# A change to a kernel

A Trainium2 kernel in raw Bass. Each change is traced through the code before it is run; then its result is given, and at the end why.

## The inputs

From the reference program:

~~~python
D_MODEL = 1024
BATCH = 1
SEQ = 256
DEPTH = 1
HEAD_DIM = 64
A_HEADS = 8
DIL_PATTERNS = ((128, 1), (512, 4), (2048, 16))
DIL_BLOCK = 128
B_HEADS = 8
B_KV_HEADS = 2
B_GROUP = B_HEADS // B_KV_HEADS
CMP_LEN = 32
CMP_STRIDE = 16
CMP_HIDDEN = 128
SEL_BLOCK = 64
SEL_TOPN = 16
SEL_Q_CHUNK = 64
CMP_OVERLAP = (1.0, 2.0, 2.0, 2.0, 1.0)
WIN_LEN = 512
WIN_BLOCK = 128
N_BRANCH = 3
REL_BUCKETS = 32
REL_MAX_DIST = 2048
N_HEADS_TOTAL = A_HEADS + B_HEADS
FFN_HIDDEN = ((-(-8 * D_MODEL // 3)) + 255) // 256 * 256
RMS_EPS = 1e-6
A_WIDTH = A_HEADS * HEAD_DIM
B_WIDTH = B_HEADS * HEAD_DIM
KV_WIDTH = B_KV_HEADS * HEAD_DIM
GATE_WIDTH = B_HEADS * N_BRANCH
IN_SPLITS = (A_WIDTH, A_WIDTH, A_WIDTH, B_WIDTH, KV_WIDTH, KV_WIDTH, KV_WIDTH, KV_WIDTH, KV_WIDTH, KV_WIDTH, GATE_WIDTH)
IN_WIDTH = sum(IN_SPLITS)
SCALE = HEAD_DIM ** -0.5
DEPTH_2 = 2
GRID_W = 64
CTX_LEN = 256
ATT_HEADS = 8
ATT_HEAD_DIM = 64
ATT_QK_DIM = ATT_HEADS * 2 * ATT_HEAD_DIM
Q_BLOCK = 128
def setup_inputs(seed=0):
    out = dict(first_inputs(seed))
    for name, value in second_inputs(seed + 1).items():
        if name != "x":
            out[name + "_2"] = value
    return out
def setup_inputs(seed=0):
    import zlib
    import numpy as np
    out = dict(_drawn_inputs(seed))
    spreads = {}
    factors = {'norm1_g': 6.628,
     'rel_bias': 3.438,
     'cmp_k_b1': 8.0,
     'cmp_v_b1': 8.0,
     'norm2_g': 3.781,
     'norm_f_g': 2.703,
     'norm_mix_g_2': 3.022,
     'conv_b_2': 8.0,
     'ssd_d_2': 8.0,
     'ssd_norm_g_2': 5.019,
     'lambda_q1_2': 3.237,
     'lambda_k1_2': 8.0,
     'lambda_q2_2': 6.235,
     'lambda_k2_2': 7.09,
     'attn_subln_g_2': 6.591}
    for name, (base, spread) in spreads.items():
        noise = np.random.default_rng([zlib.crc32(name.encode()), seed]).standard_normal(out[name].shape)
        drawn = base * np.exp(spread * noise) if base else spread * noise
        out[name] = jnp.asarray(drawn.astype(out[name].dtype))
    for name, factor in factors.items():
        out[name] = (out[name] * factor).astype(out[name].dtype)
    return out
~~~

## The kernel

This version passes the check below. Parts that the changes do not touch are left out, as marked.

~~~python
import math
from contextlib import ExitStack
import numpy as np
import concourse.bass as bass
from concourse import mybir
S = 256
T = 512
D = 1024
P = 128
KC = D // P
HD = 64
NEG = -1.0e30
# ... lines 13 to 27 left out
LINE = 383
C_ID, C_UP, C_LO, C_ONE, C_PERM = 0, 128, 256, 384, 512
C_COS, C_SIN, C_CMP, C_SEL = 640, 896, 1152, 1182
C_END = 1184
PARAM_ROWS = {
# ... lines 33 to 44 left out
ADA = {"ffn1": (0, 0, 8), "down1": (0, 8, 4), "f10": (1, 0, 8), "f20": (1, 8, 4)}
FWD = [2, 3, 0, 1]
BWD = [3, 2, 1, 0]
# ... lines 48 to 63 stand in the diff
    parts = []
    for i, ch in enumerate(YORDER[l]):
        for d, order in enumerate((FWD, BWD)):
# ... lines 67 to 89 left out
    for qt in range(2):
# ... lines 91 to 101 left out
def span(at, n):
    return slice(at, at + n)
def chunked(w):
    return w.rearrange("(c p) n -> p c n", p=P)
def weight_tiles(a):
# ... lines 107 to 110 left out
    def col(key, w, at, n=P, k0=0, k1=KC):
# ... lines 112 to 121 left out
        elif x in ("c0", "c1"):
            two(x, w1, 2048 + 64 * int(x[1]), 2176 + 64 * int(x[1]))
        elif x in ("B01a", "B01b", "B23a", "B23b"):
            r = {"B01a": 0, "B01b": 1, "B23a": 2, "B23b": 3}[x]
            two(x, w1, 1536 + 64 * r, 1792 + 64 * r)
        elif x in ("Bka", "Bkb", "Bva", "Bvb"):
# ... lines 128 to 131 left out
    for i in range(2):
        for t in range(4):
            at = (4 * i + t) * P
# ... lines 135 to 183 left out
def build(nc, a, out):
# ... lines 185 to 187 left out
    AX = mybir.AxisListType
# ... lines 189 to 199 left out
    with ctx:
        def sb(name, shape):
            return ctx.enter_context(nc.sbuf_tensor(name, shape, fp32))
        def sem(name):
            return ctx.enter_context(nc.semaphore(name))
# ... lines 205 to 208 left out
        TMP = sb("TMP", [P, 13000])
        cst = sb("cst", [P, C_END])
        prmT = sb("prmT", [P, 6, P])
# ... lines 212 to 214 left out
        small = sb("small", [P, 64])
# ... lines 216 to 218 left out
        PSA = ctx.enter_context(nc.psum_tensor("ps", [P, 8, 512], fp32))
        PS = [PSA[:, b, :] for b in range(8)]
        ident = cst[:, C_ID:C_ID + P]
# ... lines 222 to 224 left out
        def carve(region, *shapes):
            at, views = 0, []
            for shape in shapes:
                n = int(np.prod(shape))
                v = region[:, at:at + n]
                if len(shape) > 1:
                    names = "abcd"[:len(shape)]
                    v = v.rearrange(f"p ({' '.join(names)}) -> p {' '.join(names)}",
                                    **{x: k for x, k in zip(names[1:], shape[1:])})
                views.append(v)
                at += n
            assert at <= region.shape[1], (at, region.shape)
            return views
# ... lines 238 to 246 stand in the diff
        yz, attT, mT = carve(BIG, (16, T), (KC, T), (KC, T))
        csb, ec, zs = carve(BIG[:, 8192:], (4, 2, 4, P), (4, 4, P), (2, 2, T))
        hid2, = carve(BIG, (FFC, T))
        (tabs, ssq, xs, xc, xcd, cbm, btm, mt, H, ysq) = carve(
# ... lines 251 to 258 left out
        slot_full = [sem(f"slot_full{s}") for s in range(SLOTS)]
        slot_used = [sem(f"slot_used{s}") for s in range(SLOTS)]
        phase_done = sem("phase_done")
        in_x, in_c, in_rows, in_w = [sem(f"in_x{t}") for t in range(2)], sem("in_c"), sem("in_rows"), sem("in_w")
        in_ctx, in_id, in_n1, in_line = sem("in_ctx"), sem("in_ident"), sem("in_norm1"), sem("in_lines")
        in_small = sem("in_small")
        set_s, set_z = sem("set_small"), sem("set_zeroed")
        g1_t, g1_e = sem("gain1_transposed"), sem("gain1_kept")
# ... lines 267 to 273 stand in the diff
        n_sq, n_sum, n_ms, n_rt, n_x = (sem(f"norm_{x}") for x in ("squares", "sum", "mean", "root", "scaled"))
        u_sc, u_mx, u_ex, u_pn, u_tp, u_pt, u_pv, u_out = (
            {k: sem(f"{k}_{x}") for k in ("att",)}
            for x in ("scores", "max", "exp", "prob", "probT", "probTs", "value", "kept_out"))
        kept = {k: sem(f"{k}_kept") for k in ("att",)}
        ada_kept, ada_cols, ada_added = sem("ada_rows_kept"), sem("ada_columns"), sem("ada_added")
        ssd_sum, ssd_ms, ssd_rt = sem("ssd_norm_sum"), sem("ssd_norm_mean"), sem("ssd_norm_root")
        g_mid, g_free = sem("gemm_activated"), sem("gemm_free")
        rot, rot_read, roped, o_sq, o_ms, o_rt, o_nm, o_tr, o_kept, m_sig, m_free, m_done = (
            sem(f"att_{x}")
            for x in ("rotated", "rotation_read", "roped", "squares", "mean", "root", "normed", "transposed", "ready",
                      "gates", "gates_free", "merged"))
        dt_pe, dt_act, dt_dve, cs_out = sem("dt_pe"), sem("dt_act"), sem("dt_dve"), sem("cs_out")
        names = ("center", "conv", "xs", "gated", "tr", "btm", "xc", "xcd", "cbm", "states", "h", "skip",
                 "below", "mexp", "mready", "eexp", "ec", "ychunk", "y1", "ysq", "acc")
        ssd = {(l, x): sem(f"ssd{l}_{x}") for l in range(2) for x in names}
        csb_in = [sem(f"cs_broadcast{ch}") for ch in range(4)]
        out_t, out_e, out_d = sem("out_transposed"), sem("out_copied"), sem("out_stored")
# ... lines 292 to 294 left out
        g_before, at = {}, 0
# ... lines 296 to 304 left out
        def kept_of(x):
            return (p_added, int(x[1]) + 1) if x in ("c0", "c1") else (p_kept, by_act.index(x) + 1)
        def values_until(s):
            return sum(1 for u in STEPS[:s + 1] if u[0] != "C")
        def job_of(s):
# ... lines 310 to 315 stand in the diff
        def end(eng):
            eng.drain()
            eng.sem_inc(phase_done, 1)
# ... lines 319 to 321 left out
        def flat(v):
            return v.rearrange("p a b -> p (a b)")
# ... lines 324 to 333 left out
        def _(sp):
            for t in range(2):
                sp.dma_start(xin[:, t, :], a["x"][0, t * P:(t + 1) * P, :]).then_inc(in_x[t], 16)
            for n, (key, parts) in enumerate(tiles):
# ... lines 338 to 340 left out
                for where, ap in parts:
                    if where is None:
                        dst = wide_slot(s)
                    else:
                        c0, k, col0, m = where[0:4]
# ... lines 346 to 353 left out
        def _(pool):
            pool.dma_start(onehot[0:32, :], a["onehot"]).then_inc(in_line, 16)
            pool.dma_start(small[0:32, 32:48], a["rel_bias"]).then_inc(in_line, 16)
            pool.dma_start(lines_c, a["lines"]).then_inc(in_line, 16)
# ... lines 358 to 378 left out
            pool.wait_ge(line_sb, 1)
            pool.dma_start(line_dram[:, :], lines_b).then_inc(line_out, 16)
            for d, x in enumerate("kv"):
                pool.dma_start(w1c[64 * d:64 * d + 64, :, :], a[f"cmp_{x}_w1"][0].rearrange("l d h -> d l h"))\
                    .then_inc(in_w, 16)
                pool.dma_start(w2c[:, d, :], a[f"cmp_{x}_w2"][0]).then_inc(in_w, 16)
# ... lines 385 to 390 stand in the diff
                row(f"cwB{l}", a["conv_w_2"][l, 3:5].rearrange("k (r p) -> (k r) p", p=P))
                row(f"cb{l}", vec(a["conv_b_2"][l]))
            for l in range(2):
                for d, x in enumerate("fb"):
# ... lines 395 to 400 left out
            for k, x in enumerate(("q1", "k1", "q2", "k2")):
                pool.dma_start(lamv[:, k, :], a[f"lambda_{x}_2"].rearrange("(o l) d -> o (l d)", o=1)
                               .to_broadcast([P, P])).then_inc(in_small, 16)
            for l in range(2):
# ... lines 405 to 422 left out
                for g in range(NG):
                    for i, ch in enumerate(order):
                        for k, (place, d, _) in enumerate(parts):
                            if place == i:
# ... lines 427 to 429 left out
                                nc.gpsimd.tensor_tensor(e, e, xs[:, 3, ch * P:(ch + 1) * P].unsqueeze(1)
                                                        .to_broadcast([P, 4, P]), ALU.mult).then_inc(ssd[l, "ec"], 1)
# ... lines 432 to 434 left out
                    for t in range(2):
# ... lines 436 to 440 left out
                        nc.gpsimd.tensor_tensor(ssq[:, 0:nt], (ysq[:, 0, 0:nt] if g == 0 else ssq[:, 0:nt]),
                                                ysq[:, t, 0:nt], ALU.add).then_inc(ssd[l, "acc"], 1)
        @block.scalar
        def _(act):
            A = nc.scalar.activation
            def copy(dst, src):
                return A(dst, src, ACT.Copy)
# ... lines 448 to 454 left out
            def shifted(name, l, which, n):
                squares(name, n)
                k = NORMS.index(name)
                for c in range(KC):
                    act.wait_ge(n_x, 8 * k + c + 1)
                    for m, lo, hi in segments(n):
                        A(xnT[:, c, lo:hi], xnT[:, c, lo:hi], ACT.Identity, bias=modc[:, l, 24 * which + c, m:m + 1])
                end(act)
            act.dma_start(cst[:, C_ID:C_ID + P], a["const"][:, C_ID:C_ID + P]).then_inc(in_id, 16)
# ... lines 464 to 478 stand in the diff
                  scale=prmT[:, 0, c:c + 1]).then_inc(x_e[1], 1)
            def keep(x):
                act.wait_ge(p_done, ends.index(x) + 1)
                b = PS[on_bank(x)]
                if x[0] == "A" and x[2] == "k":
                    i = int(x[1])
                    if i >= 2:
                        act.wait_ge(s_sc, max(s for s, u in enumerate(STEPS) if u[0] == f"A{i - 2}") + 1)
                    last = copy(flat(qkA[:, i % 2, :, :]), b)
                elif x[0] == "A":
                    i = int(x[1])
                    if i >= 2:
                        act.wait_ge(s_pv, values_until(max(s for s, u in enumerate(STEPS) if u[0] == f"A{i - 2}")))
# ... lines 492 to 500 left out
                elif x == "mlp":
                    kb, vb = (prmT[:, 0, span(PARAM_ROWS[n][1], 1)] for n in ("kb1", "vb1"))
                    A(flat(hidk), b[:, 0:30], ACT.Gelu_apprx_tanh, bias=kb)
                    act.wait_ge(set_z, 1)
# ... lines 505 to 519 left out
            def fill(s, part):
                for x in FILL.get(s, ((), ()))[part]:
                    if x in by_act:
                        keep(x)
            def turned(s):
# ... lines 525 to 556 stand in the diff
            A(cact[:, :, 0:2], prmT[:, 0, 96:112].rearrange("p (m c) -> p c m", m=2), ACT.Silu)
            act.wait_ge(in_small, 16 * 13)
            A(small[0:64, 2:4], small[0:64, 2:4], ACT.Exp)
            act.wait_ge(set_s, 1)
            A(small[:, 12:16], small[:, 8:12], ACT.Exp).then_inc(set_s, 1)
# ... lines 562 to 577 left out
            for l in range(2):
# ... lines 579 to 609 left out
                def decays(g, i):
# ... lines 611 to 615 left out
                    for d in range(2):
                        for h in range(4):
                            last = A(mt[:, (2 * c + d) % 4, h, :], csb[:, ch, d, h, :], ACT.Relu, scale=-1.0,
                                     bias=tabs[:, 2, ch, span(g * 4 + 32 * d + h, 1)])
# ... lines 620 to 700 left out
                def prob_t(s):
                    nk = us[s][3]
# ... lines 703 to 714 left out
                for s, (h, qt, k0, nk) in enumerate(us):
# ... lines 716 to 719 left out
                    for c in range(2):
                        A(Pa[:, s % 2, c, 0:nk], PS[b + c][:, 0:nk], ACT.Exp, bias=cola[:, s % 4, c:c + 1],
                          accum_out=cola[:, s % 4, 2 + c:3 + c]).then_inc(u_ex["att"], 1)
# ... lines 723 to 771 left out
        def _(pe):
            mm = nc.tensor.matmul
# ... lines 774 to 817 left out
            def ada(ph, i):
                if ph in ADA:
                    l, first, n = ADA[ph]
# ... lines 821 to 824 left out
            def norm(name, n):
                k = NORMS.index(name)
                begin(pe, name)
                for c in range(KC):
                    pe.wait_ge(n_sq, 8 * k + c + 1)
# ... lines 830 to 837 stand in the diff
            for t in range(2):
                pe.wait_ge(x_sc[t], 1)
                for c in range(KC):
# ... lines 841 to 849 stand in the diff
            def free_bank(x):
                n = ends.index(x)
                if n >= 2:
                    evicted(ends[n - 2])
            def piece(x):
# ... lines 855 to 858 left out
                at = S if x in LAST_OF else 0
                if x in tiles_named and x not in ("Bg", "Bva", "Bvb") and not (x[0] == "A" and x[2] == "v"):
# ... lines 861 to 880 left out
                elif x[0] == "h":
                    pe.wait_ge(in_ctx, 16)
# ... lines 883 to 886 left out
                else:
# ... lines 888 to 890 left out
                    last = nc.tensor.transpose(b[:, 0:k], rows[0:k, g, :], ident[0:k, 0:k])
                if x == end_of:
                    pe.drain()
                    pe.sem_inc(p_done, 1)
# ... lines 895 to 982 stand in the diff
                begin(pe, ph)
                b = g_before[ph]
                n = len(keys_of(0))
# ... lines 986 to 1001 left out
            for l in range(2):
# ... lines 1003 to 1021 left out
                def turned(g):
                    R("xs", 4 * g + 4)
                    if g:
                        R("h", 3 * g)
                    for ch in range(4):
                        last = nc.tensor.transpose(PS[6][:, ch * P:(ch + 1) * P], xs[:, 2, ch * P:(ch + 1) * P], ident)
                    last.then_inc(ssd[l, "tr"], 1)
                    for ch in range(n_ch):
                        last = mm(PS[7][:, ch * P:(ch + 1) * P], xs[:, 2, ch * P:(ch + 1) * P],
                                  xs[:, 3, ch * P:(ch + 1) * P], start=True, stop=True)
                    last.then_inc(ssd[l, "tr"], 1)
                    if g:
                        R("xcd", 3 * g)
                        R("xc", g)
                    for ch in range(4):
                        for t in range(2):
                            last = nc.tensor.transpose(PS[4 + ch // 2][:, (ch % 2) * S + t * P:(ch % 2) * S + (t + 1) * P],
                                                       xs[:, t, ch * P:(ch + 1) * P], ident)
                    last.then_inc(ssd[l, "tr"], 1)
# ... lines 1041 to 1053 left out
                def outputs(g, i):
# ... lines 1055 to 1063 left out
                    for pair in range(2):
                        terms = []
# ... lines 1066 to 1135 left out
                def pieces(h):
# ... lines 1137 to 1156 left out
                    for t in range(4):
# ... lines 1158 to 1160 left out
                        if t == 1:
                            pe.wait_ge(kept["att"], 24 * l + 3 * h + 2)
                            for n in range(2):
                                turned = mm(PS[5][:, n * S:(n + 1) * S], cst[:, C_PERM:C_PERM + P], qk[:, h % 2, n, 0:S],
# ... lines 1165 to 1169 left out
                def scores(s):
                    h, qt, k0, nk = us[s]
                    if qt == 0:
                        pe.wait_ge(roped, 8 * l + h + 1)
                    if s >= 2:
                        pe.wait_ge(u_ex["att"], 64 * l + 2 * (s - 1))
                    for c in range(2):
                        last = mm(PS[2 * (s % 2) + c][:, 0:nk], qk[64 * c:64 * c + 64, h % 2, 0, qt * P:(qt + 1) * P],
                                  qk[64 * c:64 * c + 64, h % 2, 1, k0:k0 + nk], start=True, stop=True)
                    last.then_inc(u_sc["att"], 1)
                def turn(s):
                    nk = us[s][3]
                    pe.wait_ge(u_pn["att"], 32 * l + s + 1)
                    if s:
                        pe.wait_ge(u_pt["att"], 32 * l + s)
                    for kb in range(nk // P):
                        last = nc.tensor.transpose(PS[6][:, kb * P:(kb + 1) * P], Pa[:, s % 2, 0, kb * P:(kb + 1) * P], ident)
                    last.then_inc(u_tp["att"], 1)
                def values(s):
                    h, qt, k0, nk = us[s]
                    pe.wait_ge(u_pt["att"], 32 * l + s + 1)
                    if qt == 0:
                        pe.wait_ge(kept["att"], 24 * l + 3 * h + 3)
                    if s:
                        pe.wait_ge(u_out["att"], 32 * l + s)
                    for kb in range(nk // P):
                        last = mm(PS[7][:, qt * P:(qt + 1) * P], PTa[:, s % 2, kb * P:(kb + 1) * P],
                                  va[:, h % 2, k0 // P + kb, :], start=kb == 0, stop=kb == nk // P - 1)
                    last.then_inc(u_pv["att"], 1)
# ... lines 1199 to 1273 left out
        def _(dve):
# ... lines 1275 to 1278 left out
            def norm(name, n, gain):
# ... lines 1280 to 1282 left out
                V.tensor_scalar(rb[:, 0:n], PS[0][:, 0:n], 1.0 / D, EPS, ALU.mult, ALU.add).then_inc(n_ms, 1)
# ... lines 1284 to 1292 left out
            def ada(ph, i):
                if ph in ADA:
                    l, first, n = ADA[ph]
                    if 0 < i <= n:
                        u = first + i - 1
                        dve.wait_ge(ada_cols, 12 * l + u + 1)
                        V.tensor_tensor(modc[:, l, 4 * u:4 * u + 4, :],
                                        PS[2][:, 8 * (u % 2):8 * (u % 2) + 8].rearrange("p (t m) -> p t m", m=2),
                                        prmT[:, 1, 48 * l + 4 * u:48 * l + 4 * u + 4].unsqueeze(2).to_broadcast([P, 4, 2]),
                                        ALU.add).then_inc(ada_added, 1)
                    if i < n:
                        u = first + i
                        made(dve, ("ada", l, u, 3))
                        if 12 * l + u >= 2:
# ... lines 1307 to 1318 stand in the diff
                    .then_inc(x_ms[t], 1)
            for t in range(2):
                dve.wait_ge(x_rt[t], 1)
                V.reciprocal(small[:, 52 + t:53 + t], small[:, 50 + t:51 + t])
                dve.drain()
                V.tensor_scalar(xw[:, t, :], xin[:, t, :], small[:, 52 + t:53 + t], None, ALU.mult).then_inc(x_sc[t], 1)
            dve.wait_ge(g1_e, 1)
            dve.wait_ge(x_t[1], 1)
# ... lines 1327 to 1332 stand in the diff
                dve.wait_ge(p_done, ends.index(x) + 1)
                raw = PS[on_bank(x)][:, 0:S].rearrange("p (n l) -> p l n", l=16)
                for half in range(2):
# ... lines 1336 to 1406 stand in the diff
                    weighted(s - 1)
                if s in FILL:
                    for part in FILL[s]:
# ... lines 1410 to 1417 stand in the diff
            for k in range(2):
                V.tensor_tensor(flat(lamt[:, 2 * k:2 * k + 2, :]), lamv[:, 2 * k, :], lamv[:, 2 * k + 1, :], ALU.mult)
            dve.drain()
            V.tensor_reduce(small[:, 8:12], lamt[:, :, :], AX.X, ALU.add).then_inc(set_s, 1)
# ... lines 1422 to 1432 left out
            def residual(ph, times, n, n_tok, gate, l=0):
                begin(dve, ph)
                for i in range(times):
                    for t in range(n):
                        made(dve, last_key(ph, i, n, t))
                        for m, lo, hi in segments(n_tok):
                            h = hT[:, span(i * n + t, 1), lo:hi]
                            ps = PS[4 + t][:, lo:hi].unsqueeze(1)
# ... lines 1441 to 1464 left out
            for l in range(2):
# ... lines 1466 to 1531 left out
                def carried(g, step):
                    R("states", 3 * g + step + 1)
                    ps = PS[6 + step % 2][:, :].rearrange("p (d c) -> p d c", d=2)
# ... lines 1535 to 1725 left out
~~~

## The check

Each version is built for the chip and then run in the instruction-level simulator with its race detector on. The run must end, and the outputs must be finite and agree with the reference within bounds. A version can fail by a data race, a semaphore race, a deadlock, NaN or inf, wrong values, a read of memory that it has not written, or a refusal by the build. The simulator fills memory that was never written with NaN and refuses most reads of bytes that still belong to an earlier tile. The race detector takes semaphore waits and drains, with what follows from them, as order. Queue order serves between TensorE's matmuls and transposes, except in the row-tile case below; on another engine it does not order a compute instruction's write after an earlier compute instruction's read, whatever the distance. It also counts as data races, when nothing orders them, two engines on one PSUM bank and 32-partition quadrant, reads included; two matmuls from different row tiles of one tiling mode into one bank and quadrant; and two Pool instructions in which different Q7 cores both read or both write the same 16 partitions, the cores being counted from each operand's start partition. A wait on an engine's compute instruction covers its earlier compute instructions. Most reads of SBUF or PSUM bytes last written under another tensor's name are refused, padding included.

## Change 1, to the kernel above

~~~diff
--- before.py
+++ after.py
@@ -48,16 +48,14 @@
 FRONT = ("x0", "x1", "B", "C", "z0", "z1")
 YORDER = ([2, 3, 0, 1], [0, 1])
 JOBS = ["A0", "B0", "A1", "B1", "A2", "B2", "A3", "B3"]
-STEPS = [("A0", 1), ("A0", 0), ("C", 0), ("C", 1)]
+STEPS = [("A0",), ("C",)]
 for _j in JOBS[1:]:
-    STEPS += ([(_j, 1), (_j, 0)] if _j[0] == "A" else
-              [(_j, 1, "sel"), (_j, 1, "win"), (_j, 0, "sel"), (_j, 0, "win")])
+    STEPS += [(_j,)] if _j[0] == "A" else [(_j, 1), (_j, 0)]
 FIRST = ("A0q", "A0k", "A0v", "par0", "pos")
-FILL = {0: (("c0",), ("c1",)), 1: (("B01a", "B01b"), ("B23a", "B23b", "mlp", "Bka", "Bkb", "cmp")),
-        2: (("Bva",), ("Bvb",)), 3: (("Bg",), ("A1q",)), 4: ((), ("A1k",)), 5: ((), ("A1v",)),
-        6: (("h0",), ("h1",)), 7: (("h2",), ("h3",)), 8: ((), ("A2q",)), 9: ((), ("A2k",)), 10: ((), ("A2v",)),
-        11: (("h4",), ("h5",)), 12: (("h6",), ("h7",)), 13: (("par1",), ("par2",)), 14: ((), ("A3q",)),
-        15: ((), ("A3k",)), 16: ((), ("A3v",)), 17: ((), ("par3",)), 18: ((), ("par4",)), 19: ((), ("par5",))}
+FILL = {0: (("c0", "c1"), ("B01a", "B01b", "B23a", "B23b", "mlp", "Bka", "Bkb", "cmp")), 1: (("Bva",), ("Bvb", "Bg")),
+        2: (("A1q",), ("A1k",)), 3: (("A1v",), ()), 4: (("A2q",), ()), 5: (("A2k",), ("h0",)), 6: (("A2v",), ("h1",)),
+        7: (("A3q",), ()), 8: (("A3k",), ("h2",)), 9: (("A3v",), ("h3",)), 10: (("h4", "h5"), ("par1",)),
+        11: (("h6", "h7"), ("par2",)), 12: (("par3", "par4"), ("par5",))}
 PIECES = list(FIRST) + [x for k in sorted(FILL) for part in FILL[k] for x in part]
 LAST_OF = {"A0k": "A0q", "A1k": "A1q", "A2k": "A2q", "A3k": "A3q", "B01b": "B01a", "B23b": "B23a", "Bkb": "Bka", "Bvb": "Bva"}
 def state_parts(l):
@@ -238,9 +236,10 @@
         mix1, biasraw, xin, w1c, rows, posrow, lamv, lamt = carve(
             BIG, (KC, S), (16, S), (4, D), (32, P), (6, P), (P,), (4, P), (4, HD))
         hid1, = carve(BIG, (FC1, S))
-        (xw, qkA, vA, qB, kB, vB, SC, PT, blk, hidk, hidv, kcmp, vcmp, w2c, posT, gate1, cols, c8, Pc, PTc, onehot) = carve(
-            TMP, (2, D), (2, 2, S), (2, 2, P), (4, S), (2, S), (2, 2, P), (3, 2, S), (2, T), (32, 2, 15), (2, 15),
-            (2, 4, 32), (15,), (2, HD), (2, HD), (32,), (2, 24), (3, 6), (2, 4, 8), (2, 8, 32), (2, 2, P), (LINE,))
+        (qkA, vA, qB, kB, vB, SC, PT, blk, hidk, hidv, kcmp, vcmp, w2c, posT, gate1, cols, c8, Pc, PTc, onehot) = carve(
+            TMP, (2, 2, S), (2, 2, P), (4, S), (2, S), (2, 2, P), (3, 2, T), (2, 2 * T), (32, 2, 15), (2, 15),
+            (2, 4, 32), (15,), (2, HD), (2, HD), (32,), (2, 24), (3, 12), (4, 2, 8), (2, 2, 4, 32), (2, 2, P), (LINE,))
+        xw = SC[:, 1:3, :, :].rearrange("p s h n -> p s (h n)")
         ffs, = carve(TMP, (2, S))
         lines_c = TMP[0:16, 12100:12100 + LINE]
         lines_b = TMP[0:16, 12500:12500 + LINE]
@@ -267,7 +266,6 @@
         x_sq, x_ms, x_rt, x_sc, x_t, x_e = (
             [sem(f"x_{n}{t}") for t in range(2)] for n in ("squares", "mean", "root", "scaled", "transposed", "kept"))
         p_done, p_kept, p_added = sem("piece_done"), sem("piece_kept"), sem("piece_added")
-        s_s0 = sem("mix_scores_first")
         s_sc, s_mx, s_ex, s_pn, s_tp, s_pt, s_pv, s_job = (
             sem(f"mix_{x}") for x in ("scores", "max", "exp", "prob", "probT", "probTs", "value", "kept"))
         line_ps, line_sb, line_out, bias_in = sem("line_ps"), sem("line_sb"), sem("line_out"), sem("bias_in")
@@ -310,6 +308,11 @@
             return JOBS.index(STEPS[s][0])
         def last_of_job(s):
             return STEPS[s][0] != "C" and (s + 1 == len(STEPS) or STEPS[s + 1][0] != STEPS[s][0])
+        def blocks(u):
+            if u[0][0] == "A":
+                return [(h, at, qt, P * (qt + 1)) for qt, at in ((1, 0), (0, S)) for h in range(2)]
+            nk = P * (u[1] + 1)
+            return [(h, br * nk, u[1], nk) for h in range(2) for br in range(2)]
         def begin(eng, ph):
             if phase_no[ph]:
                 eng.wait_ge(phase_done, 3 * phase_no[ph])
@@ -385,6 +388,7 @@
             pool.wait_ge(line_out, 16)
             pool.dma_start(biasraw, bass.AP(tensor=line_dram, offset=0, ap=[[1, P], [LINE, 16], [1, S]]))\
                 .then_inc(bias_in, 16)
+            pool.dma_start(xin[:, 2:4, :], a["ctx_2"][0].rearrange("(t p) d -> p t d", p=P)).then_inc(in_ctx, 16)
             for l in range(2):
                 row(f"ada{l}", vec(a["ada_b_2"][l]))
                 row(f"cwA{l}", a["conv_w_2"][l, 0:3].rearrange("k (r p) -> (k r) p", p=P))
@@ -464,15 +468,14 @@
             g, r = PARAM_ROWS["norm1_g"]
             act.dma_start(rows[r:r + 8, g, :], a["norm1_g"][0].rearrange("(r p) -> r p", p=P)).then_inc(in_n1, 16)
             act.dma_start(cst[:, P:C_END], a["const"][:, P:C_END]).then_inc(in_c, 16)
-            act.dma_start(xin[:, 2:4, :], a["ctx_2"][0].rearrange("(t p) d -> p t d", p=P)).then_inc(in_ctx, 16)
             for t in range(2):
                 act.wait_ge(in_x[t], 16)
                 A(xw[:, t, :], xin[:, t, :], ACT.Square, accum_out=small[:, 48 + t:49 + t]).then_inc(x_sq[t], 1)
-            act.wait_ge(g1_t, 1)
-            copy(prmT[:, 0, 0:8], PS[6][:, 0:8]).then_inc(g1_e, 1)
             for t in range(2):
                 act.wait_ge(x_ms[t], 1)
                 A(small[:, 50 + t:51 + t], small[:, 50 + t:51 + t], ACT.Sqrt).then_inc(x_rt[t], 1)
+            act.wait_ge(g1_t, 1)
+            copy(prmT[:, 0, 0:8], PS[6][:, 0:8]).then_inc(g1_e, 1)
             act.wait_ge(x_t[1], 1)
             for c in range(4, 8):
                 A(xnT[:, c, 0:S], PS[c // 2][:, (c % 2) * S:(c % 2) * S + S], ACT.Copy,
@@ -525,32 +528,32 @@
                 u = STEPS[s]
                 act.wait_ge(s_tp, s + 1)
                 if u[0] == "C":
-                    last = copy(PTc[:, :, u[1], :], PS[5][:, 0:S].rearrange("p (g q) -> p g q", g=2))
+                    last = copy(PTc.rearrange("p g q n -> p (g q n)"), PS[4])
                 else:
                     if s >= 2:
                         act.wait_ge(s_pv, values_until(s - 2))
-                    n = 2 * P * (u[1] + 1)
-                    last = copy(PT[:, s % 2, 0:n], PS[5][:, 0:n])
+                    n = P * sum(nk // P for _, _, _, nk in blocks(u))
+                    last = copy(PT[:, s % 2, 0:n], PSA[:, 4:6, :].rearrange("p b n -> p (b n)")[:, 0:n])
                 last.then_inc(s_pt, 1)
             for x in FIRST:
                 if x in by_act:
                     keep(x)
-            for s in range(len(STEPS) + 2):
+            for s in range(len(STEPS) + 1):
                 if s < len(STEPS):
                     u = STEPS[s]
                     act.wait_ge(s_mx, s + 1)
                     c = cols[:, s % 3, :]
                     if u[0] == "C":
-                        last = A(Pc[:, u[1], :, 0:15], SC[:, s % 3, 0, 0:120].rearrange("p (h n) -> p h n", h=8), ACT.Exp)
+                        last = A(Pc.rearrange("p g q r n -> p g (q r) n")[:, :, :, 0:15],
+                                 SC[:, s % 3, :, 0:S].rearrange("p g (r n) -> p g r n", n=32)[:, :, :, 0:15], ACT.Exp)
                     else:
-                        nk = P * (u[1] + 1)
-                        for h in range(2):
-                            last = A(SC[:, s % 3, h, 0:nk], SC[:, s % 3, h, 0:nk], ACT.Exp, bias=c[:, h:h + 1],
-                                     accum_out=c[:, 2 + h:3 + h])
+                        for j, (h, at, _, nk) in enumerate(blocks(u)):
+                            p = SC[:, s % 3, h, at:at + nk]
+                            last = A(p, p, ACT.Exp, bias=c[:, j:j + 1], accum_out=c[:, 4 + j:5 + j])
                     last.then_inc(s_ex, 1)
                 fill(s, 0)
-                if s >= 2:
-                    turned(s - 2)
+                if s >= 1:
+                    turned(s - 1)
                 fill(s, 1)
             act.drain()
             act.wait_ge(set_z, 2)
@@ -830,8 +833,6 @@
                     last = mm(PS[0][:, 0:n], ones, xnT[:, c, 0:n], start=c == 0, stop=c == KC - 1)
                 last.then_inc(n_sum, 1)
                 end(pe)
-            pe.wait_ge(in_line, 48)
-            mm(PS[7][0:16, 0:LINE], small[0:32, 32:48], onehot[0:32, :], start=True, stop=True).then_inc(line_ps, 1)
             pe.wait_ge(in_id, 16)
             pe.wait_ge(in_n1, 16)
             nc.tensor.transpose(PS[6][:, 0:8], rows[0:8, 0, :], ident[0:8, 0:8]).then_inc(g1_t, 1)
@@ -841,9 +842,10 @@
                     last = nc.tensor.transpose(PS[c // 2][:, (c % 2) * S + t * P:(c % 2) * S + t * P + P],
                                                xw[:, t, c * P:(c + 1) * P], ident)
                 last.then_inc(x_t[t], 1)
+            pe.wait_ge(in_line, 48)
+            mm(PS[7][0:16, 0:LINE], small[0:32, 32:48], onehot[0:32, :], start=True, stop=True).then_inc(line_ps, 1)
             for t in range(2):
                 pe.wait_ge(x_e[t], 4)
-            pe.wait_ge(in_c, 16)
             x1 = lambda k: xnT[:, k, 0:S]
             def evicted(x):
                 pe.wait_ge(*kept_of(x))
@@ -895,88 +897,92 @@
             def fill(s, part):
                 for x in FILL.get(s, ((), ()))[part]:
                     piece(x)
-            def scores(s, h):
+            def scores(s):
                 u = STEPS[s]
-                b = PS[2 + s % 3]
-                if h:
-                    pe.wait_ge(s_s0, s + 1)
-                elif s >= 3:
-                    pe.wait_ge(s_mx, s - 2)
+                if s:
+                    pe.wait_ge(s_mx, s)
                 if u[0] == "C":
                     evicted("B23b")
                     evicted("cmp")
-                    for r in range(4):
-                        last = mm(b[:, (4 * h + r) * 32:(4 * h + r) * 32 + 15],
-                                  qB[64 * h:64 * h + 64, r, u[1] * P:(u[1] + 1) * P], kcmp[64 * h:64 * h + 64, :],
-                                  start=True, stop=True)
+                    for qt in range(2):
+                        for r in range(4):
+                            for g in range(2):
+                                last = mm(PS[2 + g][:, (4 * qt + r) * 32:(4 * qt + r) * 32 + 15],
+                                          qB[64 * g:64 * g + 64, r, qt * P:(qt + 1) * P], kcmp[64 * g:64 * g + 64, :],
+                                          start=True, stop=True)
                 else:
                     i = int(u[0][1])
-                    if u[0][0] == "A":
-                        evicted(u[0] + "k")
-                        q, k = qkA[:, i % 2, 0, :], qkA[:, i % 2, 1, :]
-                    else:
-                        evicted("Bkb")
-                        q, k = qB[:, i, :], kB[:, int(u[2] == "win"), :]
-                    nk = P * (u[1] + 1)
-                    last = mm(b[:, h * nk:(h + 1) * nk], q[64 * h:64 * h + 64, u[1] * P:(u[1] + 1) * P],
-                              k[64 * h:64 * h + 64, 0:nk], start=True, stop=True)
-                last.then_inc(s_sc if h else s_s0, 1)
+                    evicted(u[0] + "k" if u[0][0] == "A" else "Bkb")
+                    todo = blocks(u)
+                    if u[0][0] == "B":
+                        todo = [todo[0], todo[2], todo[1], todo[3]]
+                    for h, at, qt, nk in todo:
+                        q = qkA[:, i % 2, 0, :] if u[0][0] == "A" else qB[:, i, :]
+                        k = qkA[:, i % 2, 1, :] if u[0][0] == "A" else kB[:, int(at > 0), :]
+                        last = mm(PS[2 + h][:, at:at + nk], q[64 * h:64 * h + 64, qt * P:(qt + 1) * P],
+                                  k[64 * h:64 * h + 64, 0:nk], start=True, stop=True)
+                last.then_inc(s_sc, 1)
             def turn(s):
                 u = STEPS[s]
                 pe.wait_ge(s_pn, s + 1)
                 if s:
                     pe.wait_ge(s_pt, s)
+                n = 0
                 if u[0] == "C":
                     for g in range(2):
-                        last = nc.tensor.transpose(PS[5][:, g * P:(g + 1) * P], Pc[:, u[1], 4 * g:4 * g + 4, :]
-                                                   .rearrange("p r n -> p (r n)"), ident)
+                        for qt in range(2):
+                            last = nc.tensor.transpose(PS[4][:, n * P:(n + 1) * P], Pc[:, g, qt, :, :]
+                                                       .rearrange("p r n -> p (r n)"), ident)
+                            n += 1
                 else:
-                    for h in range(2):
-                        for kb in range(u[1] + 1):
-                            n = h * (u[1] + 1) + kb
-                            last = nc.tensor.transpose(PS[5][:, n * P:(n + 1) * P], SC[:, s % 3, h, kb * P:(kb + 1) * P], ident)
+                    for h, at, _, nk in blocks(u):
+                        for kb in range(nk // P):
+                            last = nc.tensor.transpose(PS[4 + n // 4][:, (n % 4) * P:(n % 4 + 1) * P],
+                                                       SC[:, s % 3, h, at + kb * P:at + (kb + 1) * P], ident)
+                            n += 1
                 last.then_inc(s_tp, 1)
             def values(s):
                 u = STEPS[s]
                 if u[0] == "C":
                     return
-                i, qt = int(u[0][1]), u[1]
+                i = int(u[0][1])
                 pe.wait_ge(s_pt, s + 1)
                 job = job_of(s)
                 out = PS[6 + job % 2]
                 if job >= 2:
                     pe.wait_ge(s_job, job - 1)
-                terms = []
-                if u[0][0] == "B" and u[2] == "sel":
-                    evicted("Bvb")
-                    terms.append([(vcmp[32 * i:32 * i + 32, h, :], PTc[32 * i:32 * i + 32, h, qt, :]) for h in range(2)])
-                for kb in range(qt + 1):
-                    if u[0][0] == "A":
-                        evicted(u[0] + "v")
-                        v = vA[:, i % 2, kb, :]
-                    else:
-                        v = vB[:, int(u[2] == "win"), kb, :]
-                    terms.append([(v[:, 64 * h:64 * h + 64], PT[:, s % 2, (h * (qt + 1) + kb) * P:(h * (qt + 1) + kb + 1) * P])
-                                  for h in range(2)])
-                opens = len(u) == 2 or u[2] == "sel"
-                closes = len(u) == 2 or u[2] == "win"
-                for n, term in enumerate(terms):
-                    for h, (lhs, rhs) in enumerate(term):
-                        last = mm(out[64 * h:64 * h + 64, qt * P:(qt + 1) * P], lhs, rhs,
-                                  start=opens and n == 0, stop=closes and n == len(terms) - 1)
+                evicted(u[0] + "v" if u[0][0] == "A" else "Bvb")
+                first = {}
+                n = 0
+                for j, (h, at, qt, nk) in enumerate(blocks(u)):
+                    first[j] = n
+                    n += nk // P
+                for qt in ((1, 0) if u[0][0] == "A" else (u[1],)):
+                    terms = []
+                    if u[0][0] == "B":
+                        terms.append([(vcmp[32 * i:32 * i + 32, h, :], PTc[32 * i:32 * i + 32, h, qt, :]) for h in range(2)])
+                    pairs = [(0, 1)] if u[0][0] == "A" and qt else [(2, 3)] if u[0][0] == "A" else [(0, 2), (1, 3)]
+                    for br, pair in enumerate(pairs):
+                        for kb in range(qt + 1):
+                            v = vA[:, i % 2, kb, :] if u[0][0] == "A" else vB[:, br, kb, :]
+                            terms.append([(v[:, 64 * h:64 * h + 64],
+                                           PT[:, s % 2, (first[j] + kb) * P:(first[j] + kb + 1) * P])
+                                          for h, j in enumerate(pair)])
+                    for n, term in enumerate(terms):
+                        for h, (lhs, rhs) in enumerate(term):
+                            last = mm(out[64 * h:64 * h + 64, qt * P:(qt + 1) * P], lhs, rhs,
+                                      start=n == 0, stop=n == len(terms) - 1)
                 last.then_inc(s_pv, 1)
             for x in FIRST:
                 piece(x)
-            for s in range(len(STEPS) + 3):
+            for s in range(len(STEPS) + 2):
                 if s < len(STEPS):
-                    scores(s, 0)
+                    scores(s)
                 fill(s, 0)
-                if s >= 3:
-                    values(s - 3)
-                if s < len(STEPS):
-                    scores(s, 1)
-                if 2 <= s < len(STEPS) + 2:
-                    turn(s - 2)
+                if s >= 2:
+                    values(s - 2)
+                if 1 <= s <= len(STEPS):
+                    turn(s - 1)
                 fill(s, 1)
             end(pe)
             def dense(ph, times, keys_of, dst, rhs, chunks=KC):
@@ -1307,12 +1313,9 @@
                             dve.wait_ge(ada_cols, 12 * l + u - 1)
                         V.tensor_copy(arow[:, u % 2, :], PS[u % 2][:, :]).then_inc(ada_kept, 1)
             V.memset(hidv.rearrange("p g r n -> p (g r n)"), 0.0)
-            V.memset(Pc.rearrange("p q h n -> p (q h n)"), 0.0).then_inc(set_z, 1)
+            V.memset(Pc.rearrange("p g q r n -> p (g q r n)"), 0.0).then_inc(set_z, 1)
             V.memset(flat(cact), 0.0).then_inc(set_z, 1)
             dve.sem_inc(g_free, 4)
-            dve.wait_ge(in_line, 48)
-            dve.wait_ge(line_ps, 1)
-            V.tensor_tensor(lines_b, PS[7][0:16, 0:LINE], lines_c, ALU.add).then_inc(line_sb, 1)
             for t in range(2):
                 dve.wait_ge(x_sq[t], 1)
                 V.tensor_scalar(small[:, 50 + t:51 + t], small[:, 48 + t:49 + t], 1.0 / D, EPS, ALU.mult, ALU.add)\
@@ -1327,6 +1330,9 @@
             for c in range(4):
                 V.tensor_scalar(xnT[:, c, 0:S], PS[c // 2][:, (c % 2) * S:(c % 2) * S + S], prmT[:, 0, c:c + 1], None,
                                 ALU.mult).then_inc(x_e[0], 1)
+            dve.wait_ge(in_line, 48)
+            dve.wait_ge(line_ps, 1)
+            V.tensor_tensor(lines_b, PS[7][0:16, 0:LINE], lines_c, ALU.add).then_inc(line_sb, 1)
             def windows(x):
                 g = int(x[1])
                 dve.wait_ge(*kept_of("pos"))
@@ -1336,71 +1342,85 @@
                     last = V.tensor_tensor(blk[:, 16 * half:16 * half + 16, g, :], raw[:, :, half:half + 15],
                                            posT[:, 16 * half:16 * half + 16].unsqueeze(2).to_broadcast([P, 16, 15]), ALU.add)
                 last.then_inc(p_added, 1)
-            def gate_of(u, h):
-                return gate1[:, u[1], span(12 * h + 3 * int(u[0][1]) + (1 if u[2] == "sel" else 2), 1)]
             def maximum(s):
                 u = STEPS[s]
                 c = cols[:, s % 3, :]
                 dve.wait_ge(s_sc, s + 1)
                 if s >= 3:
                     dve.wait_ge(s_tp, s - 2)
-                ps = PS[2 + s % 3]
                 if u[0] == "C":
-                    sc = SC[:, s % 3, 0, 0:120].rearrange("p (h n) -> p h n", h=8)
-                    c = c8[:, u[1], :, :]
-                    V.scalar_tensor_tensor(out=sc, in0=ps[:, 0:S].rearrange("p (h n) -> p h n", h=8)[:, :, 0:15],
-                                           scalar=HD ** -0.5, in1=cst[:, C_CMP + 15 * u[1]:C_CMP + 15 * u[1] + 15]
-                                           .unsqueeze(1).to_broadcast([P, 8, 15]), op0=ALU.mult, op1=ALU.add)
-                    dve.drain()
-                    V.tensor_reduce(c[:, 0, :], sc, AX.X, ALU.max)
-                    dve.drain()
-                    V.tensor_scalar(c[:, 0, :], c[:, 0, :], -1e20, None, ALU.max)
-                    dve.drain()
-                    V.tensor_tensor(sc, sc, c[:, 0, :].unsqueeze(2).to_broadcast([P, 8, 15]), ALU.subtract)\
+                    dve.wait_ge(in_c, 16)
+                    for g in range(2):
+                        for qt in range(2):
+                            V.scalar_tensor_tensor(
+                                out=SC[:, s % 3, g, qt * P:(qt + 1) * P].rearrange("p (r n) -> p r n", n=32)[:, :, 0:15],
+                                in0=PS[2 + g][:, qt * P:(qt + 1) * P].rearrange("p (r n) -> p r n", n=32)[:, :, 0:15],
+                                scalar=HD ** -0.5, in1=cst[:, C_CMP + 15 * qt:C_CMP + 15 * qt + 15].unsqueeze(1)
+                                .to_broadcast([P, 4, 15]), op0=ALU.mult, op1=ALU.add)
+                    sc = SC[:, s % 3, :, 0:S].rearrange("p g (r n) -> p g r n", n=32)[:, :, :, 0:15]
+                    dve.drain()
+                    V.tensor_reduce(c8[:, 0, :, :], sc, AX.X, ALU.max)
+                    dve.drain()
+                    V.tensor_scalar(flat(c8[:, 0, :, :]), flat(c8[:, 0, :, :]), -1e20, None, ALU.max)
+                    dve.drain()
+                    V.tensor_tensor(sc, sc, c8[:, 0, :, :].unsqueeze(3).to_broadcast([P, 2, 8, 15]), ALU.subtract)\
                         .then_inc(s_mx, 1)
+                    return
+                i = int(u[0][1])
+                if u[0][0] == "A":
+                    heads = biasraw[:, 2 * i:2 * i + 2, :]
+                    for at, nk in ((0, S), (S, P)):
+                        V.scalar_tensor_tensor(out=SC[:, s % 3, :, at:at + nk], in0=PSA[:, 2:4, at:at + nk], scalar=HD ** -0.5,
+                                               in1=heads[:, :, 0:nk][:, :, ::-1], op0=ALU.mult, op1=ALU.add)
+                    dve.drain()
+                    V.tensor_reduce(c[:, 0:2], SC[:, s % 3, :, 0:S], AX.X, ALU.max, negate=True)
+                    V.tensor_reduce(c[:, 2:4], SC[:, s % 3, :, S:S + P], AX.X, ALU.max, negate=True).then_inc(s_mx, 1)
                 else:
-                    i, nk = int(u[0][1]), P * (u[1] + 1)
-                    heads = biasraw[:, 2 * i:2 * i + 2, :] if u[0][0] == "A" else biasraw[:, 8 + i:13 + i:4, :]
-                    V.scalar_tensor_tensor(out=SC[:, s % 3, :, 0:nk], in0=ps[:, 0:2 * nk].rearrange("p (h n) -> p h n", h=2),
-                                           scalar=HD ** -0.5, in1=heads[:, :, 0:nk][:, :, ::-1], op0=ALU.mult, op1=ALU.add)
-                    dve.drain()
-                    V.tensor_reduce(c[:, 0:2], SC[:, s % 3, :, 0:nk], AX.X, ALU.max, negate=True).then_inc(s_mx, 1)
+                    nk = P * (u[1] + 1)
+                    sc = SC[:, s % 3, :, 0:2 * nk].rearrange("p h (b n) -> p h b n", b=2)
+                    for h in range(2):
+                        V.scalar_tensor_tensor(out=sc[:, h, :, :], in0=PS[2 + h][:, 0:2 * nk].rearrange("p (b n) -> p b n", b=2),
+                                               scalar=HD ** -0.5, in1=biasraw[:, 8 + 4 * h + i, 0:nk][:, ::-1].unsqueeze(1)
+                                               .to_broadcast([P, 2, nk]), op0=ALU.mult, op1=ALU.add)
+                    dve.drain()
+                    V.tensor_reduce(c[:, 0:4].rearrange("p (h b) -> p h b", h=2), sc, AX.X, ALU.max, negate=True)\
+                        .then_inc(s_mx, 1)
             def weighted(s):
                 u = STEPS[s]
                 c = cols[:, s % 3, :]
                 dve.wait_ge(s_ex, s + 1)
                 if u[0] == "C":
-                    p = Pc[:, u[1], :, 0:15]
-                    c = c8[:, u[1], :, :]
+                    p = Pc.rearrange("p g q r n -> p g (q r) n")[:, :, :, 0:15]
                     dve.wait_ge(*kept_of("Bg"))
-                    V.tensor_reduce(c[:, 1, :], p, AX.X, ALU.add)
-                    dve.drain()
-                    V.tensor_scalar(c[:, 1, :], c[:, 1, :], 1e-30, None, ALU.max)
-                    dve.drain()
-                    V.reciprocal(c[:, 2, :], c[:, 1, :])
-                    dve.drain()
-                    V.tensor_tensor(c[:, 3, :], c[:, 2, :], gate1[:, u[1], 0:24:3], ALU.mult)
-                    dve.drain()
-                    V.tensor_tensor(p, p, c[:, 3, :].unsqueeze(2).to_broadcast([P, 8, 15]), ALU.mult).then_inc(s_pn, 1)
-                else:
-                    nk = P * (u[1] + 1)
-                    V.reciprocal(c[:, 4:6], c[:, 2:4])
-                    dve.drain()
-                    for h in range(2):
-                        p = SC[:, s % 3, h, 0:nk]
-                        if u[0][0] == "A":
-                            last = V.tensor_scalar(p, p, c[:, 4 + h:5 + h], None, ALU.mult)
-                        else:
-                            last = V.tensor_scalar(p, p, c[:, 4 + h:5 + h], gate_of(u, h), ALU.mult, ALU.mult)
-                    last.then_inc(s_pn, 1)
+                    V.tensor_reduce(c8[:, 1, :, :], p, AX.X, ALU.add)
+                    dve.drain()
+                    V.tensor_scalar(flat(c8[:, 1, :, :]), flat(c8[:, 1, :, :]), 1e-30, None, ALU.max)
+                    dve.drain()
+                    V.reciprocal(flat(c8[:, 2, :, :]), flat(c8[:, 1, :, :]))
+                    dve.drain()
+                    V.tensor_tensor(c8[:, 3, :, :].rearrange("p g (q r) -> p g q r", q=2),
+                                    c8[:, 2, :, :].rearrange("p g (q r) -> p g q r", q=2),
+                                    gate1.rearrange("p q (g r b) -> p g q r b", g=2, b=3)[:, :, :, :, 0], ALU.mult)
+                    dve.drain()
+                    V.tensor_tensor(p, p, c8[:, 3, :, :].unsqueeze(3).to_broadcast([P, 2, 8, 15]), ALU.mult).then_inc(s_pn, 1)
+                    return
+                V.reciprocal(c[:, 8:12], c[:, 4:8])
+                dve.drain()
+                for j, (h, at, qt, nk) in enumerate(blocks(u)):
+                    p = SC[:, s % 3, h, at:at + nk]
+                    if u[0][0] == "A":
+                        last = V.tensor_scalar(p, p, c[:, 8 + j:9 + j], None, ALU.mult)
+                    else:
+                        gate = gate1[:, qt, span(12 * h + 3 * int(u[0][1]) + 1 + (at > 0), 1)]
+                        last = V.tensor_scalar(p, p, c[:, 8 + j:9 + j], gate, ALU.mult, ALU.mult)
+                last.then_inc(s_pn, 1)
             def job_out(s):
                 u = STEPS[s]
                 dve.wait_ge(s_pv, values_until(s))
                 n = int(u[0][1]) + 4 * (u[0][0] == "B")
                 V.tensor_copy(mix1[:, n, :], PS[6 + job_of(s) % 2][:, 0:S]).then_inc(s_job, 1)
-            dve.wait_ge(in_c, 16)
             dve.wait_ge(bias_in, 16)
-            for s in range(len(STEPS) + 4):
+            for s in range(len(STEPS) + 3):
                 if s < len(STEPS):
                     maximum(s)
                 if 1 <= s <= len(STEPS):
@@ -1410,8 +1430,8 @@
                         for x in part:
                             if x in ("c0", "c1"):
                                 windows(x)
-                if s >= 4 and last_of_job(s - 4):
-                    job_out(s - 4)
+                if s >= 3 and last_of_job(s - 3):
+                    job_out(s - 3)
             dve.wait_ge(in_small, 16 * 13)
             for d in range(2):
                 V.tensor_copy(dcol[64 * d:64 * d + 64, :, :], dall[64 * d:64 * d + 64, :, d::2])
~~~

### Trace

1. The diff, hunk by hunk.
 - `STEPS`/`FILL`: 13 steps, `0:A0, 1:C, 2:(B0,1), 3:(B0,0), 4:A1, 5-6:B1, 7:A2, 8-9:B2, 10:A3, 11-12:B3`; pieces redistributed.
 - TMP carve: `xw` becomes a view of `SC[:, 1:3]`; `SC`, `PT`, `cols`, `c8`, `Pc` reshaped.
 - `s_s0` removed; `blocks(u)` added.
 - ctx DMA moves from the ACT queue to Pool, semaphore `in_ctx`.
 - ACT: `g1` copy after the two Sqrts; `turned` reads banks 4-5; exps per block.
 - PE: line matmul (bank 7) after the x transposes; `in_c` wait removed; scores in banks 2-3, transposes in 4-5, values in 6-7.
 - DVE: line addition after `x_e`; `in_c` wait moves into C; `maximum`, `weighted` and loop offsets rewritten.

2. Does the carve fit below `lines_c` at column 12100? Running totals: qkA 1024, vA 1536, qB 2560, kB 3072, vB 3584, SC (3·2·512) 6656, PT 8704, blk 9664, hidk 9694, hidv 9950, kcmp 9965, vcmp 10093, w2c 10221, posT 10253, gate1 10301, cols 10337, c8 10401, Pc 10913, PTc 11425, onehot 11808. `lines_c` starts at 12100, so nothing overlaps.

3. Does `xw` collide with SC? `SC[:, 1:3, :, :]` flattens contiguously to `[P, 2, 1024]`. ACT writes Square results there, DVE waits `x_sq`, then writes scaled x, and PE transposes it. DVE executes `dve.wait_ge(x_t[1], 1)` before the loop, which covers both transpose sets. `maximum(1)` and `maximum(2)` first write those slots afterwards. All of this is under the name TMP. Closed.

4. Start-up cycle? Pool waits `line_sb`, now produced after `x_e[0]`. That needs `x_t`, which needs SP's x load, ACT's `in_id` and `in_n1` loads, and the Sqrts; all are issued without a printed wait on Pool's later work. PE's `in_line` DMAs precede Pool's wait. The `h` pieces use ctx under `pe.wait_ge(in_ctx, 16)`. DVE waits `g1_e` after writing xw, and ACT's copy waits only for the transpose of gain. No cycle.

5. Who reads `cst` past the identity before `in_c`? The printed early PE lines use only `ident`, guarded by `in_id`; DVE's mask read has `dve.wait_ge(in_c, 16)` in C. PE's `ones` in `norm` follows `begin`, hence DVE's phase end. Piece bodies at 861-890 are partly left out, so an unseen early use cannot be excluded, but none is printed.

6. Scores and row tiles. Head h contracts on rows 64h and writes `PS[2 + h]`; C does the same with g. The old `s_s0` separated two row tiles in one bank; now bank 2 only ever receives rows 0-63 and bank 3 rows 64-127, and `s_s0` is not needed for that. Widths: A uses 256+128=384 columns, B at most 512, C 256. Each group is one matmul, so a later `start` that clears bits loses no sum (the Trainium skill's PSUM page: it clears bits, not data).
 Can PE overwrite scores being read? `pe.wait_ge(s_mx, s)` requires `maximum(s-1)`, whose PSUM reads precede a drain and the increment. Closed. The initial x contents of banks 2-3 are covered by the `x_e` waits.

7. Block indices. A: j=0 (h0,qt1), 1 (h1,qt1), 2 (h0,qt0), 3 (h1,qt0). The maxima `c[:,0:2]` and `c[:,2:4]` match that order. B: j=2h+br, and the reduction `(h b)` matches. Sums go to 4-7, reciprocals to 8-11 of 12. Bias `8 + 4*h + i` equals the old slice `8+i:13+i:4`. Gate offset `1 + (at > 0)` gives sel 1, win 2. Correct.

8. Transposes to values. A: six blocks, `first`={0,2,4,5}, so qt1 uses PT blocks 0-1 and 2-3, qt0 uses 4 and 5. B qt1: eight blocks, `first`={0,2,4,6}, pairs (0,2) and (1,3). PT width 1024 holds eight. The copy of 768, 512 or 1024 columns reads only blocks just transposed in banks 4-5. For C the transpose order g outer, qt inner fits `PTc` `(g q n)`, and rows are 32r+n, as `PTc[32*i:32*i+32, h, qt, :]` expects.
 Accumulation: h selects different quadrants; in A the qt1 group closes before qt0 starts, and B's sums stay in one call. No open group is cleared. The K=32 compressed term precedes K=128 terms: a different tiling mode, so the same-mode row-tile rule is not met within a step. B0 and B1 row tiles in bank 7 are separated by `s_job`.

9. Step C. Masked scores are written only where n<15, and every read uses the same `0:15`. `Pc` is zeroed whole; ACT passes `act.wait_ge(set_z, 1)` in `mlp` (fill 0, part 1) before exp(1). `c8` is (q r) in the last dimension; the gate view `g q r` matches it. Operands have three free dimensions at most, which matches the three 3-D patterns the Trainium skill gives for the Vector tensor-tensor layout. One PSUM input each. In-place writes of `sc` and `p` follow drains after the reductions.

10. Slot reuse. `maximum(s)` writes SC and cols slot s%3 after `s_tp >= s-2`: turn(s-3) finished, hence `s_pn`, hence `s_ex`. For s=3 this is `s_tp>=1`. PT: `turned(s)` waits values(s-2): s=2 waits 1; s=3 waits 1, and slot 1 was unused by C; s=5 waits 3 (A0, both B0 steps). Banks 4-5: `s_pt >= s` before turn(s). Banks 6-7: job 2 waits `s_job>=1`, job 3 waits 2. Bank 7's line read precedes DVE's first `s_mx`, so B0 is ordered after it; bank 6's gain copy is earlier on ACT than the first `s_pt`.

11. Do the loops cycle? Trip 1: PE scores(1) needs `s_mx>=1`, B23b and cmp, kept by ACT after exp(0); DVE maximum(1), then weighted(0); PE turn(0); ACT turned(0). Trip 2: scores(2) precedes weighted(1), which waits for `Bg`, issued in PE's fill(1,1) and kept in ACT's. Trip 6: values(4) waits `s_job>=1`, posted at DVE trip 3. A2v's keep waits `s_pv>=1`; A3k waits `s_sc>=5`; A3v waits `s_pv>=4`, posted at PE trip 6, before ACT trip 9. Last trips: PE 14 runs values(12), ACT 13 turned(12), DVE 15 job_out(12).
 Bank release two ends back: `h4` needs A3v (ACT fill 9,0), `par4` needs par2 (11,1), `par5` needs par3 (12,0). Each is earlier on ACT than anything waiting for PE's current place. Every old piece recurs once in `FILL`. No deadlock.

12. Summing up: the riskiest new access is the shared score banks 2-3, rewritten every step; `pe.wait_ge(s_mx, s)` closes it, with the per-head banks closing the row-tile hazard. The xw alias is closed by `x_t[1]`. What remains is the unprinted use of `cst` and banks in the pieces. The forecast is a pass.

Verdict before the run: it passes the check (chance of passing: 85 in 100).

### Result

The version failed with a data race.

~~~text
RaceCondition: Single-core race (core 0)
READ(prmT) without proper synchronization with prior op WRITE(prmT) which is Activation instruction #8, but this READ is only synchronized with Activation instructions through #7.
Prior Instruction I-1701 : ACT Activation wait:S[gain1_transposed]>=1 out=[dt.float32@prmT_set:[[768, 128], [1, 8]]] in=[dt.float32@ps_set+3072:[[4096, 128], [1, 8]], 0, 1, 0] func=ActivationFunctionType.Copy  update:S[gain1_kept]++1
Current Instruction I-1703 : ACT Activation wait:S[x_transposed1]>=1 out=[dt.float32@xnT_set+2048:[[4096, 128], [1, 256]]] in=[dt.float32@ps_set+1024:[[4096, 128], [1, 256]], 0, dt.float32@prmT_set+4:[[768, 128], [1, 1]], 0] func=ActivationFunctionType.Copy  update:S[x_kept1]++1
~~~

## Trying a fix

I-1701 is ACT's gain copy into `prmT[:, 0, 0:8]`, Activation instruction #8, which posts `gain1_kept`. I-1703 is the first ACT scaling: it writes `xnT` for c=4 and reads prmT column 4 as its scale. Its wait `x_transposed1>=1` covers Activation instructions only through #7, the second Sqrt: Sqrt, `x_rt[1]`, DVE's scaling, `x_sc[1]`, PE's transposes, `x_t[1]`. Before the change the copy preceded both Sqrts, so that chain covered it; moving the copy below them set the race off. Queue order does not make the copy's result visible. A repair has to order the copy before all four scale reads. One ACT wait on `g1_e` does so and keeps the new position of the copy. DVE's printed scale reads already follow `dve.wait_ge(g1_e, 1)`.

~~~diff
--- before.py
+++ after.py
@@ -477,4 +477,5 @@
             act.wait_ge(g1_t, 1)
             copy(prmT[:, 0, 0:8], PS[6][:, 0:8]).then_inc(g1_e, 1)
+            act.wait_ge(g1_e, 1)
             act.wait_ge(x_t[1], 1)
             for c in range(4, 8):
~~~

The wait counts the copy's own increment, so all four ACT scale reads follow its completed write. It cannot deadlock: the copy needs only `g1_t`, which PE posts before its x transposes, and the increment precedes the wait on the queue. No count or space changes. The remaining risk is a second fault that this early stop hid, in the rewritten mixing loop or in left-out piece bodies that relied on the removed `in_c` wait; the printed waits speak for a pass. Chance of passing: 77 in 100.

The patched version passed the check.

The pass confirms that the missing order between ACT's copy and its four scale reads was the only fault this check found; the patched version was not run on a chip. The added wait on `g1_e` cures it and keeps the new position of the copy. Moving the copy back above the Sqrts would also restore it, at the cost of that hunk.

## Why change 1 failed

The deciding rule is that ACT's queue order is no order for a read of an earlier result. It comes from the check's message, and the Trainium skill's VectorE page agrees: it measured a ScalarE accumulator output read stale as the next op's `scale`. A wait on an engine's compute instruction covers that instruction and the engine's earlier compute instructions, and before the change that alone ordered ACT's own reads of the gain columns after the copy; DVE's reads had their own wait on `g1_e`.

Harm on a chip is not shown: the output here is a plain one, and the PE transposes issued after `g1_t` probably leave the copy time to land, though nothing guarantees it.

The trace in hindsight. Step 1 recorded "`g1` copy after the two Sqrts", but no later step asked what the old order had provided. Step 4 touched the copy only for a cycle ("ACT's copy waits only for the transpose of gain") and mentioned DVE's wait on `g1_e`. It also called the `in_line` DMAs PE's; the printed code issues them from Pool, and PE only waits for them, which leaves the finding of no cycle standing. ACT's own reader in the same hunk, `scale=prmT[:, 0, c:c + 1]`, was never checked, so same-engine order was in effect assumed.

The printed lines were enough: following `act.wait_ge(x_t[1], 1)` back to ACT would have shown it.

Step 12 named the wrong riskiest access: the shared score banks were not where the version failed, and the patched version passed with them unchanged. Its statement that only unprinted uses remained open was false too, since ACT's unordered scale read is printed. The recounts in steps 2, 7, 8 and 10 hold.

To carry over. When an instruction moves past another on its own engine, and that engine is not TensorE, take each later instruction of that engine that touches the same bytes, where at least one of the two writes them. Where the moved instruction is a compute instruction, follow the later one's waits back to the engine and check that they still end on a compute instruction at or after the moved instruction, or that a drain stands between the two. A chain through other engines that returns to an earlier instruction does not cover it.
